# Finer-grained residual loads and earlier prefetch at the out-projection and FFN boundaries, with shared group-rstd semaphores and a plainer Parts container

A Trainium2 kernel in raw Bass, reviewed for correctness before it was run.

## The reference

~~~python
import jax, jax.numpy as jnp
from jax import lax
import numpy as np
D_MODEL = 1024
BATCH = 1
SEQ = 2048
DEPTH = 1
HEAD_DIM = D_MODEL // 16
N_ATTN_HEADS = 8
N_KV_HEADS = 2
GQA_GROUP = N_ATTN_HEADS // N_KV_HEADS
WINDOW = 128
BLOCK = 128
N_CONV_GROUPS = 4
CONV_WIDTH = N_CONV_GROUPS * HEAD_DIM
CONV_K = 3
N_MEM_HEADS = 4
N_MEM = 256
ATTN_WIDTH = N_ATTN_HEADS * HEAD_DIM
KV_WIDTH = N_KV_HEADS * HEAD_DIM
MEM_WIDTH = N_MEM_HEADS * HEAD_DIM
MIX_WIDTH = ATTN_WIDTH + CONV_WIDTH + MEM_WIDTH
IN_PROJ_WIDTH = ATTN_WIDTH + 2 * KV_WIDTH + 3 * CONV_WIDTH + MEM_WIDTH
SPLIT_POINTS = (
    ATTN_WIDTH,
    ATTN_WIDTH + KV_WIDTH,
    ATTN_WIDTH + 2 * KV_WIDTH,
    ATTN_WIDTH + 2 * KV_WIDTH + CONV_WIDTH,
    ATTN_WIDTH + 2 * KV_WIDTH + 2 * CONV_WIDTH,
    ATTN_WIDTH + 2 * KV_WIDTH + 3 * CONV_WIDTH,
)
D_FF = ((8 * D_MODEL // 3 + 255) // 256) * 256
EPS = 1e-6
NEG_INF = -1e30
kernel_name = "hymba_conv_swa_memory_hybrid"
def rms_norm(x, g):
    xf = x.astype(jnp.float32)
    y = xf * lax.rsqrt(jnp.mean(xf * xf, axis=-1, keepdims=True) + EPS)
    return (y * g.astype(jnp.float32)).astype(x.dtype)
def alibi_slopes():
    return jnp.asarray(2.0 ** (-8.0 * np.arange(1, N_ATTN_HEADS + 1) / N_ATTN_HEADS), dtype=jnp.float32)
def sliding_window_attention(q, k, v, sinks):
    B, S = q.shape[0], q.shape[1]
    nb = S // BLOCK
    qb = q.reshape(B, nb, BLOCK, N_KV_HEADS, GQA_GROUP, HEAD_DIM)
    def band(t):
        tb = t.reshape(B, nb, BLOCK, N_KV_HEADS, HEAD_DIM)
        prev = jnp.pad(tb[:, :-1], ((0, 0), (1, 0), (0, 0), (0, 0), (0, 0)))
        return jnp.concatenate([prev, tb], axis=2)
    kb, vb = band(k), band(v)
    scores = jnp.einsum('bnqhgd,bnkhd->bnhgqk', qb, kb).astype(jnp.float32) * (HEAD_DIM ** -0.5)
    q_idx = jnp.arange(BLOCK)[:, None]
    k_idx = jnp.arange(2 * BLOCK)[None, :]
    dist = q_idx + BLOCK - k_idx
    key_pos = jnp.arange(nb)[:, None] * BLOCK - BLOCK + jnp.arange(2 * BLOCK)[None, :]
    valid = ((dist >= 0) & (dist < WINDOW))[None] & (key_pos >= 0)[:, None, :]
    slopes = alibi_slopes().reshape(N_KV_HEADS, GQA_GROUP)
    bias = -slopes[:, :, None, None] * dist.astype(jnp.float32)
    scores = jnp.where(valid[None, :, None, None], scores + bias[None, None], NEG_INF)
    sink = jnp.broadcast_to(sinks.astype(jnp.float32).reshape(1, 1, N_KV_HEADS, GQA_GROUP, 1, 1),
                            scores.shape[:-1] + (1,))
    probs = jax.nn.softmax(jnp.concatenate([scores, sink], axis=-1), axis=-1)[..., :-1]
    out = jnp.einsum('bnhgqk,bnkhd->bnqhgd', probs.astype(v.dtype), vb)
    return out.reshape(B, S, ATTN_WIDTH)
def short_gated_conv(h, b_gate, c_gate, conv_w, conv_b):
    S = h.shape[1]
    u = c_gate * h
    u_pad = jnp.pad(u, ((0, 0), (CONV_K - 1, 0), (0, 0)))
    conv = sum(conv_w[j] * u_pad[:, j:j + S] for j in range(CONV_K)) + conv_b
    return b_gate * conv
def memory_cross_attention(q, mem_n, w_mem_kv, mem_q_norm, mem_k_norm):
    B, S = q.shape[0], q.shape[1]
    q = rms_norm(q.reshape(B, S, N_MEM_HEADS, HEAD_DIM), mem_q_norm)
    kv = mem_n @ w_mem_kv
    k, v = jnp.split(kv, 2, axis=-1)
    k = rms_norm(k.reshape(B, -1, N_MEM_HEADS, HEAD_DIM), mem_k_norm)
    v = v.reshape(B, -1, N_MEM_HEADS, HEAD_DIM)
    scores = jnp.einsum('bshd,bmhd->bhsm', q, k).astype(jnp.float32) * (HEAD_DIM ** -0.5)
    probs = jax.nn.softmax(scores, axis=-1)
    out = jnp.einsum('bhsm,bmhd->bshd', probs.astype(v.dtype), v)
    return out.reshape(B, S, MEM_WIDTH)
def hybrid_mixer(xn, mem_n, w_in, q_norm, k_norm, attn_sinks, conv_w, conv_b, w_mem_kv,
                 mem_q_norm, mem_k_norm, out_norm_attn, out_norm_conv, out_norm_mem, w_out):
    B, S = xn.shape[0], xn.shape[1]
    proj = xn @ w_in
    q_a, k_a, v_a, c_h, c_b, c_c, q_m = jnp.split(proj, SPLIT_POINTS, axis=-1)
    q_a = rms_norm(q_a.reshape(B, S, N_ATTN_HEADS, HEAD_DIM), q_norm)
    k_a = rms_norm(k_a.reshape(B, S, N_KV_HEADS, HEAD_DIM), k_norm)
    v_a = v_a.reshape(B, S, N_KV_HEADS, HEAD_DIM)
    attn_out = sliding_window_attention(q_a, k_a, v_a, attn_sinks)
    conv_out = short_gated_conv(c_h, c_b, c_c, conv_w, conv_b)
    mem_out = memory_cross_attention(q_m, mem_n, w_mem_kv, mem_q_norm, mem_k_norm)
    merged = jnp.concatenate([rms_norm(attn_out, out_norm_attn),
                              rms_norm(conv_out, out_norm_conv),
                              rms_norm(mem_out, out_norm_mem)], axis=-1)
    return merged @ w_out
def swiglu_ffn(xn, w_gate, w_up, w_down):
    return (jax.nn.silu(xn @ w_gate) * (xn @ w_up)) @ w_down
def setup_inputs(seed: int = 0) -> dict:
    key = jax.random.key(seed)
    ks = jax.random.split(key, 24)
    f32 = jnp.float32
    def normal(k, shape, scale):
        return jax.random.normal(k, shape, f32) * scale
    def gain(k, shape):
        return 1.0 + 0.05 * jax.random.normal(k, shape, f32)
    L = DEPTH
    return {
        "x": jax.random.normal(ks[0], (BATCH, SEQ, D_MODEL), f32),
        "mem": jax.random.normal(ks[1], (BATCH, N_MEM, D_MODEL), f32),
        "norm_mix": gain(ks[2], (L, D_MODEL)),
        "w_in": normal(ks[3], (L, D_MODEL, IN_PROJ_WIDTH), D_MODEL ** -0.5),
        "q_norm": gain(ks[4], (L, HEAD_DIM)),
        "k_norm": gain(ks[5], (L, HEAD_DIM)),
        "attn_sinks": normal(ks[6], (L, N_ATTN_HEADS), 0.5),
        "conv_w": normal(ks[7], (L, CONV_K, CONV_WIDTH), CONV_K ** -0.5),
        "conv_b": normal(ks[8], (L, CONV_WIDTH), 0.01),
        "norm_mem": gain(ks[9], (L, D_MODEL)),
        "w_mem_kv": normal(ks[10], (L, D_MODEL, 2 * MEM_WIDTH), D_MODEL ** -0.5),
        "mem_q_norm": gain(ks[11], (L, HEAD_DIM)),
        "mem_k_norm": gain(ks[12], (L, HEAD_DIM)),
        "out_norm_attn": gain(ks[13], (L, ATTN_WIDTH)),
        "out_norm_conv": gain(ks[14], (L, CONV_WIDTH)),
        "out_norm_mem": gain(ks[15], (L, MEM_WIDTH)),
        "w_out": normal(ks[16], (L, MIX_WIDTH, D_MODEL), MIX_WIDTH ** -0.5),
        "norm_ffn": gain(ks[17], (L, D_MODEL)),
        "w_gate": normal(ks[18], (L, D_MODEL, D_FF), D_MODEL ** -0.5),
        "w_up": normal(ks[19], (L, D_MODEL, D_FF), D_MODEL ** -0.5),
        "w_down": normal(ks[20], (L, D_FF, D_MODEL), D_FF ** -0.5),
    }
def reference(x, mem, norm_mix, w_in, q_norm, k_norm, attn_sinks, conv_w, conv_b, norm_mem,
              w_mem_kv, mem_q_norm, mem_k_norm, out_norm_attn, out_norm_conv, out_norm_mem,
              w_out, norm_ffn, w_gate, w_up, w_down):
    for l in range(DEPTH):
        xn = rms_norm(x, norm_mix[l])
        mem_n = rms_norm(mem, norm_mem[l])
        x = x + hybrid_mixer(xn, mem_n, w_in[l], q_norm[l], k_norm[l], attn_sinks[l], conv_w[l],
                             conv_b[l], w_mem_kv[l], mem_q_norm[l], mem_k_norm[l],
                             out_norm_attn[l], out_norm_conv[l], out_norm_mem[l], w_out[l])
        x = x + swiglu_ffn(rms_norm(x, norm_ffn[l]), w_gate[l], w_up[l], w_down[l])
    return x
_drawn_inputs = setup_inputs
def setup_inputs(seed=0):
    import zlib
    import numpy as np
    out = dict(_drawn_inputs(seed))
    spreads = {}
    factors = {'q_norm': 7.289,
     'conv_b': 8.0,
     'mem_q_norm': 2.907,
     'mem_k_norm': 3.21,
     'out_norm_conv': 3.128,
     'out_norm_mem': 3.131,
     'attn_sinks': 6.304,
     'out_norm_attn': 3.966,
     'norm_ffn': 3.467}
    for name, (base, spread) in spreads.items():
        noise = np.random.default_rng([zlib.crc32(name.encode()), seed]).standard_normal(out[name].shape)
        drawn = base * np.exp(spread * noise) if base else spread * noise
        out[name] = __import__('jax').numpy.asarray(drawn.astype(out[name].dtype))
    for name, factor in factors.items():
        out[name] = (out[name] * factor).astype(out[name].dtype)
    return out
~~~

## The kernel before

This version passed the check below.

Parts that the change does not touch are left out, as marked.

~~~python
from contextlib import ExitStack
import numpy as np
import concourse.bass as bass
from concourse import mybir
F32 = mybir.dt.float32
F32R = mybir.dt.float32r
ALU = mybir.AluOpType
ACT = mybir.ActivationFunctionType
AX_X = mybir.AxisListType.X
P = 128
D = 1024
DC = D // P
SEQ = 2048
TILES = SEQ // P
HD = 64
HEADS = 8
CONV_CH = 256
CC = CONV_CH // P
MEM = 256
MEM_HEADS = 4
MEM_W = MEM_HEADS * HD
UNITS = 6
SLOTS = 2 * UNITS
KEYS = 2 * P
QK = 512 + P + MEM_W
QK_HEADS = QK // HD
PROJ = 2 * QK
GROUP = 448
GROUPS = PROJ // GROUP
FF = 2816
PAIRS = FF // (2 * P)
HALF = SEQ // 2
HT = HALF // P
BANK = 512
EPS = 1e-6
MASKED = -1e30
ACT_SET = "natural_log_exp_and_others"
V0, H0, C0, B0 = 0, P, P + CONV_CH, P + 2 * CONV_CH
QG, KG, MQG, MKG, CW, CB, SINK, MEANS, EPS4, THREE, ONE, COLS = 0, 1, 2, 3, 4, 10, 12, 20, 23, 24, 25, 26
GROUP_CHUNKS = (range(0, 4), range(4, 6), range(6, 8))
def unit_heads(u):
    return 4 * (u % 2) + 2 * (u // 2) if u < 4 else 8 + 2 * (u - 4)
def unit_rows(u):
    e = u % 2
    return slice(HD * e, HD * e + HD)
class Parts:
    def __init__(self, **parts):
        self.__dict__.update(parts)
class Steps:
    def __init__(self, engine, semaphore, per):
        self.engine, self.semaphore, self.per, self.round, self.k = engine, semaphore, per, 0, 0
    def start(self, i):
        self.round, self.k = i, 0
    def then_wait(self, instruction):
        self.k += 1
        assert self.k <= self.per
        instruction.then_inc(self.semaphore, 1)
        self.engine.wait_ge(self.semaphore, self.round * self.per + self.k)
def three_passes(pe, out, wh, wl, xh, xl, start, stop):
    pe.matmul(out, wh, xh, start=start, stop=False)
    pe.matmul(out, wh, xl, start=False, stop=False)
    return pe.matmul(out, wl, xh, start=False, stop=stop)
def rsqrt_table(act, steps, z, ln, v4):
    steps.then_wait(act.activation(ln, v4, ACT.Ln))
    return act.activation(z, ln, ACT.Exp, scale=-0.5)
def rsqrt_newton(pool, steps, z, v4, t, three):
    steps.then_wait(pool.tensor_tensor(t, z, z, ALU.mult))
    steps.then_wait(pool.tensor_tensor(t, t, v4, ALU.mult))
    steps.then_wait(pool.tensor_tensor(t, three, t, ALU.subtract))
    return pool.tensor_tensor(z, z, t, ALU.mult)
def load_w_out(sp, o, c):
    if c >= 4:
        sp.wait_ge(o.wl_ready, c - 3)
    sp.dma_start(o.stage[c % 4], o.w_out[:, c, :]).then_inc(o.stage_in[c % 4], 16)
def high_w_out(act, o, c):
    act.wait_ge(o.stage_in[c % 4], 16 * (c // 4 + 1))
    act.activation(o.wh[:, c, :], o.stage[c % 4], ACT.Copy, scale=o.gains[:, c:c + 1]).then_inc(o.wh_ready, 1)
def low_w_out(dve, o, c):
    dve.wait_ge(o.wh_ready, c + 1)
    dve.scalar_tensor_tensor(out=o.wl[:, c, :], in0=o.stage[c % 4], scalar=o.gains[:, c:c + 1], in1=o.wh[:, c, :],
                             op0=ALU.mult, op1=ALU.subtract).then_inc(o.wl_ready, 1)
def load_mixed(sp, o, j):
    sp.dma_start(o.mt, o.mixed[j + o.first_tile]).then_inc(o.mt_in, 16)
def load_y(sp, o, part):
    tiles = slice(o.first_tile + 4 * part, o.first_tile + 4 * part + 4)
    sp.dma_start(o.y[:, 4 * part:4 * part + 4, :], o.x[tiles].rearrange("t p d -> p t d")).then_inc(o.y_in[part], 16)
def high_mixed(act, o, j):
    act.wait_ge(o.mt_in, 16 * j + 16)
    act.activation(o.mh[j % 2][:, :, :], o.mt, ACT.Copy).then_inc(o.mh_ready, 1)
def low_mixed(pool, o, j):
    pool.wait_ge(o.mh_ready, j + 1)
    pool.tensor_tensor(o.ml[j % 2][:, :, :], o.mt.rearrange("p (c q) -> p c q", c=DC), o.mh[j % 2][:, :, :],
                       ALU.subtract).then_inc(o.ml_ready, 1)
def group_table(act, o, shared):
    tiles = slice(o.first_tile, o.first_tile + HT)
    rsqrt_table(act, Steps(act, o.r_ln, 1), shared.rall[:, tiles, :], shared.tmp[:, tiles, :],
                shared.stats[:, tiles, :]).then_inc(o.r_table, 1)
def group_newton(pool, o, shared):
    tiles = slice(o.first_tile, o.first_tile + HT)
    pool.wait_ge(o.r_table, 1)
    rsqrt_newton(pool, Steps(pool, o.r_pool, 3), shared.rall[:, tiles, :], shared.stats[:, tiles, :],
                 shared.tmp[:, tiles, :], shared.three[:, tiles, :]).then_inc(o.r_ready, 1)
def mixer_phase(nc, block, sem, banks, d, mixed, shared, o):
    x, mem, cols, gain_mix, gain_mem, masks = d["x"], d["mem"], d["cols"], d["gain_mix"], d["gain_mem"], d["masks"]
    w_in, w_mem, ident_d = d["w_in"], d["w_mem"], d["ident"]
    gain, ident, stats = shared.gain, shared.ident, shared.stats
    place = ExitStack()
    def sb(name, shape, dt=F32):
        return place.enter_context(nc.sbuf_tensor(name, shape, dt))
    wh = sb("w_in_high", [P, DC, PROJ], F32R)
    wl = sb("w_in_low", [P, DC, PROJ], F32R)
    xt = sb("xt", [P, D])
    xs = sb("xs", [P, D])
    with nc.sbuf_tensor("early_tiles", [P, 2, D], F32) as early_tiles:
        pass
    xh = sb("x_high", [P, DC, P], F32R)
    xl = sb("x_low", [P, DC, P], F32R)
# ... lines 118 to 222 left out
    def _(sp):
        sp.dma_start(early[0], mem[0]).then_inc(early_in[0], 16)
        sp.dma_start(gain[:, :], gain_mem).then_inc(gain_mem_in, 16)
        sp.dma_start(region[:, 0:DC * 2 * MEM_W], w_mem).then_inc(w_mem_in, 16)
        for c in range(3):
            sp.dma_start(stage[c], w_in[:, c, :]).then_inc(stage_in[c], 16)
        sp.wait_ge(xs_ready, 2)
        sp.dma_start(gain[:, :], gain_mix).then_inc(gain_mix_in, 16)
        sp.dma_start(stage[3], w_in[:, 3, :]).then_inc(stage_in[3], 16)
        for c in range(4, DC):
            sp.wait_ge(wl_ready, c - 3)
            sp.dma_start(stage[c % 4], w_in[:, c, :]).then_inc(stage_in[c % 4], 16)
        sp.dma_start(xt[:, :], x[1]).then_inc(x_in, 16)
        sp.wait_ge(wl_ready, DC)
        sp.dma_start(mask[:, :, :], masks).then_inc(mask_in, 16)
        sp.dma_start(shared.out_gains[:, :], d["out_gain"]).then_inc(shared.out_gains_in, 16)
        def store(t):
            sp.wait_ge(mix_parts, 3 * t + 3)
            sp.dma_start(mixed[t], region2[:, D:2 * D]).then_inc(mix_out, 16)
        with sp.Fori(0, TILES - 2) as t:
            sp.wait_ge(xs_ready, t + 4)
            sp.dma_start(xt[:, :], x[t + 2]).then_inc(x_in, 16)
            store(t)
        store(TILES - 2)
        sp.wait_ge(proj_done, GROUPS * TILES)
        for c in range(4):
            load_w_out(sp, o, c)
        sp.wait_ge(mix_out, 16 * HT)
        load_mixed(sp, o, 0)
        sp.dma_start(gain[:, :], d["gain_ffn"]).then_inc(shared.gain_ffn_in, 16)
        for c in range(4, DC):
            load_w_out(sp, o, c)
        sp.wait_ge(o.ml_ready, 1)
        load_mixed(sp, o, 1)
        for part in range(2):
            load_y(sp, o, part)
        store(TILES - 1)
    @block.tensor
    def _(pe):
        def turn_x(i):
            pe.wait_ge(xs_ready, i + 1)
            for b in range(2):
                for c in range(4):
                    last = pe.transpose(turn[b][:, c * P:(c + 1) * P], xs[:, (4 * b + c) * P:(4 * b + c + 1) * P],
                                        ident[:, :])
                last.then_inc(x_turned, 1)
        def project(g, first=False):
            cols_g = slice(g * GROUP, (g + 1) * GROUP)
            for c in range(DC):
                if first:
                    pe.wait_ge(wl_ready, c + 1)
                last = three_passes(pe, proj[g % 2][:, 0:GROUP], xh[:, c, :], xl[:, c, :],
                                    wh[:, c, cols_g], wl[:, c, cols_g], c == 0, c == DC - 1)
            last.then_inc(proj_done, 1)
        def scores_of(u):
            for n in range(2):
                rows = unit_rows(u)
                if u < 4:
                    q, keys = qT[rows, 2 * (u // 2) + n, :], kT[rows, :]
                else:
                    q, keys = mqT[rows, n, :], kmT[rows, n, :]
                last = pe.matmul(sc[u % 2][:, n * KEYS:(n + 1) * KEYS], q, keys, start=True, stop=True)
# ... lines 285 to 416 left out
    def _(act):
        x_steps = Steps(act, act_x, 3)
        q_steps = Steps(act, act_q, 2)
        def x_rstd(i, before=None):
# ... lines 421 to 426 left out
            x_steps.start(i)
            x_steps.then_wait(act.activation(xs[:, :], xt[:, :] if before is None else before, ACT.Square,
                                             accum_out=ssq[:, :]))
            x_steps.then_wait(act.activation(xv[:, :], ssq[:, :], ACT.Identity, bias=small[:, EPS4:EPS4 + 1],
                                             scale=4.0 / D))
            rsqrt_table(act, x_steps, xr[:, :], xln[:, :], xv[:, :]).then_inc(xy_ready, 1)
        def q_rstd(i, n=QK_HEADS):
            act.wait_ge(qss_ready, i + 1)
            q_steps.start(i)
            q_steps.then_wait(act.activation(qv[:, 0:n], qss[:, 0:n], ACT.Identity, bias=small[:, EPS4:EPS4 + 1],
                                             scale=4.0 / HD))
            rsqrt_table(act, q_steps, qr[:, 0:n], qln[:, 0:n], qv[:, 0:n]).then_inc(qy_ready, 1)
        def split_x(t):
            for b in range(2):
# ... lines 441 to 478 left out
        def take_pT(t, u, first=False):
            act.wait_ge(p_turned, UNITS * t + u + 1)
            if not first:
                act.wait_ge(pv_done if u < 4 else mpv_done, t)
            h = unit_heads(u)
            to = pT[:, :, h:h + 2, :] if u < 4 else mpT[:, :, h - 8:h - 6, :]
            act.activation(to, turn[(u + 1) % 2][:, :].rearrange("p (b h q) -> p b h q", b=2, h=2),
                           ACT.Copy).then_inc(pT_ready, 1)
        def split_w(c):
            act.wait_ge(stage_in[c % 4], 16 * (c // 4 + 1))
            act.activation(wh[:, c, :], stage[c % 4], ACT.Copy).then_inc(wh_ready, 1)
        def tile(t, first=False, norm=True, final=False):
            nxt = t + 1
# ... lines 492 to 498 left out
            if final:
                act.wait_ge(shared.out_gains_in, 16)
                high_w_out(act, o, 0)
                high_w_out(act, o, 1)
# ... lines 503 to 523 left out
            if final:
                high_w_out(act, o, 5)
                act.wait_ge(stats_taken, HT)
                group_table(act, o, shared)
            else:
# ... lines 529 to 549 left out
        act.dma_start(small[:, :], cols).then_inc(small_in, 16)
        act.dma_start(ident[:, :], ident_d).then_inc(small_in, 16)
        act.dma_start(early[1], mem[1]).then_inc(early_in[1], 16)
        act.dma_start(early[2], x[0]).then_inc(early_in[2], 16)
# ... lines 554 to 588 left out
    def _(dve):
# ... lines 590 to 601 left out
        def low_w(c):
            dve.wait_ge(wh_ready, c + 1)
            dve.tensor_tensor(wl[:, c, :], stage[c % 4], wh[:, c, :], ALU.subtract).then_inc(wl_ready, 1)
        def head_sums(i, of, n=QK_HEADS):
            dve.wait_ge(q_squared, i + 1)
# ... lines 607 to 655 left out
        def take_stats(t):
            dve.wait_ge(stats_done, t + 1)
            dve.tensor_scalar(stats[:, t, :], matt[:, 0:3], 4 * EPS, None, ALU.add).then_inc(stats_taken, 1)
        def tile(t, first=False, norm=True, final=False):
            nxt = t + 1
# ... lines 661 to 674 left out
            if final:
                dve.wait_ge(shared.out_gains_in, 16)
                low_w_out(dve, o, 0)
            maxima(t, 3, first)
# ... lines 679 to 722 left out
    def _(pool):
# ... lines 724 to 732 left out
        def x_newton(i):
            pool.wait_ge(xy_ready, i + 1)
            x_steps.start(i)
            rsqrt_newton(pool, x_steps, xr[:, :], xv[:, :], xn2[:, :], small[:, THREE:THREE + 1]).then_inc(xr_ready, 1)
        def q_square(i, out, of):
            pool.tensor_tensor(out, of, of, ALU.mult).then_inc(q_squared, 1)
        def q_norm(i, of, n=QK_HEADS):
            pool.wait_ge(qy_ready, i + 1)
            q_steps.start(i)
            three = small[:, THREE:THREE + 1].to_broadcast([P, n])
            q_steps.then_wait(rsqrt_newton(pool, q_steps, qr[:, 0:n], qv[:, 0:n], qn2[:, 0:n], three))
            heads = of.rearrange("p (h d) -> p h d", d=HD)
            by = qr[:, 0:n].unsqueeze(2).to_broadcast([P, n, HD])
# ... lines 746 to 792 left out
        pool.memset(shared.three[:, :, :], 3.0)
        pool.memset(shared.eps4[:, :], 4 * EPS).then_inc(shared.consts_set, 1)
        pool.memset(uT[:, :, 0:2], 0.0).then_inc(hist_ready, 1)
        pool.memset(kT[:, 0:P], 0.0).then_inc(k_shifted, 1)
# ... lines 797 to 807 left out
        pool.memset(region[:, 0:HEADS * (KEYS + 1)], 0.0).then_inc(cleared, 1)
        pool.wait_ge(wl_ready, DC - 1)
        pool.tensor_copy(scores[:, :, KEYS], small[:, SINK:SINK + HEADS]).then_inc(sinks_set, 1)
        x_newton(3)
# ... lines 812 to 815 left out
        tile(0, first=True)
        with pool.Fori(1, TILES - 2) as t:
            tile(t)
        tile(TILES - 2, norm=False)
        tile(TILES - 1, norm=False, final=True)
        low_mixed(pool, o, 0)
        pool.wait_ge(shared.consts_set, 1)
        group_newton(pool, o, shared)
        square_mix(TILES - 1)
    final_steps.free_banks = {(0, 0): (proj_taken, GROUPS * TILES), (1, 0): (proj_taken, GROUPS * TILES),
                              (0, 1): (exp_ready, UNITS * TILES), (1, 1): (exp_ready, UNITS * TILES),
                              (0, 2): (mix_parts, 3 * TILES - 1), (1, 2): (stats_taken, TILES)}
    final_steps.slot1_free = (mix_parts, 3 * TILES - 1)
    final_steps.all_free = (mix_out, 16 * TILES)
    return final_steps
def out_resources(sem, half, d, mixed, tail, shared):
    n = half
    return Parts(
        half=half, first_tile=half * HT, w_out=d["w_out"], mixed=mixed, x=d["x"], gains=shared.out_gains,
        wh=tail.high.rearrange("p (c n) -> p c n", c=DC), wl=tail.low.rearrange("p (c n) -> p c n", c=DC),
        stage=[tail.raw[:, s * D:(s + 1) * D] for s in range(4)],
        mt=tail.raw[:, 4 * D:5 * D], ys=tail.raw[:, 5 * D:6 * D],
        mh=tail.mh, ml=tail.ml, y=tail.y,
        stage_in=[sem(f"o{n}_stage{s}_in") for s in range(4)],
        mt_in=sem(f"o{n}_mt_in"),
        y_in=[sem(f"o{n}_y{p}_in") for p in range(2)],
        wh_ready=sem(f"o{n}_wh_ready"),
        wl_ready=sem(f"o{n}_wl_ready"),
        mh_ready=sem(f"o{n}_mh_ready"),
        ml_ready=sem(f"o{n}_ml_ready"),
        r_ln=sem(f"o{n}_r_ln"), r_table=sem(f"o{n}_r_table"),
        r_pool=sem(f"o{n}_r_pool"), r_ready=sem(f"o{n}_r_ready"),
    )
def out_phase(nc, block, sem, banks, half, tail, shared, o, before):
    wh, wl, mh, ml, y, ys, xh, xl = o.wh, o.wl, o.mh, o.ml, o.y, o.ys, tail.xh, tail.xl
    ident, gain, rall = shared.ident, shared.gain, shared.rall
    ssq, yv, yln, yr, yn2 = (shared.y_small[:, k:k + 1] for k in range(5))
    ml_ready = o.ml_ready
    turn = banks[0:2]
    parts = [banks[2:8:2], banks[3:8:2]]
    LAST = HT - 1
    out_done = sem(f"out_done_{half}")
    last_done = sem(f"last_done_{half}")
    last_taken = sem(f"last_taken_{half}")
    y_ready = sem(f"y_ready_{half}")
    yy_ready = sem(f"yy_ready_{half}")
    yr_ready = sem(f"yr_ready_{half}")
    ys_ready = sem(f"ys_ready_{half}")
    y_turned = sem(f"y_turned_{half}")
    yh_ready = sem(f"yh_ready_{half}")
    yl_ready = sem(f"yl_ready_{half}")
    act_y, pool_y, dve_y = sem(f"act_y_{half}"), sem(f"pool_y_{half}"), sem(f"dve_y_{half}")
    final_steps = Parts(last_done=last_done, last_taken=last_taken, yl_ready=yl_ready, y_turned=y_turned,
                                  w_out_split=o.wl_ready)
    @block.sync
    def _(sp):
        with sp.Fori(2, HT) as j:
            sp.wait_ge(ml_ready, j)
            load_mixed(sp, o, j)
        if half == 0:
            sp.wait_ge(*before.all_free)
    @block.tensor
    def _(pe):
        def group(slot, n, g, first=False):
            if first:
                pe.wait_ge(*before.free_banks[n, g])
            for c in GROUP_CHUNKS[g]:
                if first and n == 0:
                    pe.wait_ge(o.wl_ready, c + 1)
                done = three_passes(pe, parts[n][g][:, :], mh[slot][:, c, :], ml[slot][:, c, :],
                                    wh[:, c, n * BANK:(n + 1) * BANK], wl[:, c, n * BANK:(n + 1) * BANK],
                                    c == GROUP_CHUNKS[g][0], c == GROUP_CHUNKS[g][-1])
            return done
        def project(slot, n, first=False):
            for g in range(3):
                done = group(slot, n, g, first)
            done.then_inc(out_done, 1)
        def turn_y(j, first=False):
            pe.wait_ge(ys_ready, j + 1)
            for b in range(2):
                if not first:
                    pe.wait_ge(yl_ready, 2 * j + b - 1)
                for c in range(4):
                    done = pe.transpose(turn[b][:, c * P:(c + 1) * P], ys[:, (4 * b + c) * P:(4 * b + c + 1) * P],
                                        ident[:, :])
                done.then_inc(y_turned, 1)
        def tile(j, slot, first=False):
            pe.wait_ge(ml_ready, j + 1)
            for n in range(2):
                pe.wait_ge(y_ready, 2 * j + n - 1)
                project(slot, n)
            turn_y(j - 1, first)
        pe.wait_ge(ml_ready, 1)
        project(0, 0, first=True)
        if half == 0:
            before.mean_squares()
        project(0, 1, first=True)
        tile(1, 1, first=True)
        with pe.Fori(1, HT // 2 - 1) as k:
            tile(2 * k, 0)
            tile(2 * k + 1, 1)
        tile(LAST - 1, 0)
        pe.wait_ge(ml_ready, LAST + 1)
        pe.wait_ge(y_ready, 2 * LAST)
        for g in range(3):
            group(1, 0, g)
            group(1, 1, g).then_inc(last_done, 1)
        turn_y(LAST - 1)
        final_steps.turn_y = lambda: turn_y(LAST)
    @block.scalar
    def _(act):
        y_steps = Steps(act, act_y, 3)
        def y_rstd(j):
            if j == LAST:
                act.wait_ge(last_taken, 3)
            else:
                act.wait_ge(y_ready, 2 * j + 2)
            if j:
                act.wait_ge(y_turned, 2 * j)
            y_steps.start(j)
            y_steps.then_wait(act.activation(ys, y[:, j, :], ACT.Square, accum_out=ssq))
            y_steps.then_wait(act.activation(yv, ssq, ACT.Identity, bias=shared.eps4[:, :], scale=4.0 / D))
            rsqrt_table(act, y_steps, yr, yln, yv).then_inc(yy_ready, 1)
        def high_y(j):
            for b in range(2):
                act.wait_ge(y_turned, 2 * j + b + 1)
                act.activation(xh[:, 4 * b:4 * b + 4, j * P:(j + 1) * P],
                               turn[b][:, :].rearrange("p (c q) -> p c q", c=4), ACT.Copy).then_inc(yh_ready, 1)
        if half:
            act.preload_act_table_set(ACT_SET)
            group_table(act, o, shared)
        act.wait_ge(shared.consts_set, 1)
        act.wait_ge(*before.slot1_free)
        high_mixed(act, o, 1)
        for j in range(LAST):
# ... lines 951 to 954 left out
            if j == 0:
                act.wait_ge(*before.all_free)
            if j < LAST - 1:
                high_y(j)
        final_steps.high_y, final_steps.y_rstd = high_y, y_rstd
    @block.vector
    def _(dve):
        y_steps = Steps(dve, dve_y, 4)
        def add(j, n, g):
            yn = y[:, j, n * BANK:(n + 1) * BANK]
            t = o.first_tile + j
            return dve.scalar_tensor_tensor(out=yn, in0=parts[n][g][:, :], scalar=rall[:, t, g:g + 1], in1=yn,
                                            op0=ALU.mult, op1=ALU.add)
        def add_groups(j):
            y_steps.start(j)
            for n in range(2):
                dve.wait_ge(out_done, 2 * j + n + 1)
                for g in range(2):
                    y_steps.then_wait(add(j, n, g))
                add(j, n, 2).then_inc(y_ready, 1)
        def add_last(g):
            dve.wait_ge(last_done, g + 1)
            add(LAST, 0, g)
            add(LAST, 1, g).then_inc(last_taken, 1)
            dve.wait_ge(last_taken, g + 1)
        def scale_y(j):
            dve.wait_ge(yr_ready, j + 1)
            dve.scalar_tensor_tensor(out=ys, in0=y[:, j, :], scalar=yr, in1=gain[:, :],
                                     op0=ALU.mult, op1=ALU.mult).then_inc(ys_ready, 1)
        def low_y(j):
            for b in range(2):
                dve.wait_ge(yh_ready, 2 * j + b + 1)
                part = slice(4 * b, 4 * b + 4)
                dve.tensor_tensor(xl[:, part, j * P:(j + 1) * P], turn[b][:, :].rearrange("p (c q) -> p c q", c=4),
                                  xh[:, part, j * P:(j + 1) * P], ALU.subtract).then_inc(yl_ready, 1)
        dve.wait_ge(o.r_ready, 1)
        dve.wait_ge(o.y_in[0], 16)
        if half == 0:
            dve.wait_ge(shared.gain_ffn_in, 16)
        for j in range(LAST):
            if j == 4:
                dve.wait_ge(o.y_in[1], 16)
            add_groups(j)
            scale_y(j)
            if j:
                low_y(j - 1)
        final_steps.add, final_steps.scale_y, final_steps.low_y = add_last, scale_y, low_y
    @block.gpsimd
    def _(pool):
        y_steps = Steps(pool, pool_y, 3)
        def y_norm(j):
            pool.wait_ge(yy_ready, j + 1)
            y_steps.start(j)
            rsqrt_newton(pool, y_steps, yr, yv, yn2, shared.three[:, 0, 0:1]).then_inc(yr_ready, 1)
        if half:
            group_newton(pool, o, shared)
        pool.wait_ge(*before.slot1_free)
        low_mixed(pool, o, 1)
        for j in range(HT):
            if j + 2 < HT:
                low_mixed(pool, o, j + 2)
            y_norm(j)
    return final_steps
def ffn_phase(nc, block, sem, banks, half, d, out, tail, shared, before, nxt):
    w_gu, w_down = d["w_gu"], d["w_down"]
    y, xh, xl = tail.y, tail.xh, tail.xl
    gu_raw = tail.raw[:, 0:4 * D].rearrange("p (c n) -> p c n", c=2)
    dn_raw = tail.raw[:, 4 * D:6 * D]
# ... lines 1023 to 1029 left out
    DOWNS = HT
# ... lines 1031 to 1043 left out
    stored = sem(f"stored_{half}")
    first_tile = half * HT
    all_downs = 2 * DOWNS * PAIRS
    @block.sync
    def _(sp):
        def load_gu(c, q):
            sp.dma_start(gu_raw[:, c, :], w_gu[q]).then_inc(gu_in[c], 16)
        sp.wait_ge(before.w_out_split, DC)
        load_gu(0, 0)
        load_gu(1, 1)
        sp.wait_ge(before.y_turned, 2 * HT)
        sp.dma_start(dn_raw, w_down[0]).then_inc(dn_in, 16)
        with sp.Fori(1, PAIRS) as p:
            for c in range(2):
                sp.wait_ge(gul_ready, 2 * p + c - 1)
                load_gu(c, 2 * p + c)
            sp.wait_ge(dnl_ready, p)
            sp.dma_start(dn_raw, w_down[p]).then_inc(dn_in, 16)
        if nxt:
            for c in range(4):
                if c % 2 == 0:
                    sp.wait_ge(gul_ready, 2 * PAIRS - 1 + c // 2)
                load_w_out(sp, nxt, c)
            sp.wait_ge(dnl_ready, PAIRS)
            load_mixed(sp, nxt, 0)
            for c in range(4, DC):
                load_w_out(sp, nxt, c)
            sp.wait_ge(nxt.ml_ready, 1)
            load_mixed(sp, nxt, 1)
        for k in range(HT):
            tb, j = k // 4, k % 4
            sp.wait_ge(y_added, all_downs - 2 * DOWNS + DOWNS * tb + 2 * j + 2)
            sp.dma_start(out[first_tile + k], y[:, k, :]).then_inc(stored, 16)
            if nxt and k % 4 == 3:
                sp.wait_ge(stored, 16 * (k + 1))
                load_y(sp, nxt, tb)
        sp.wait_ge(stored, 16 * HT)
    @block.tensor
    def _(pe):
        def unit(p, tb, c, wait_banks=True):
            n = 2 * tb + c
            pe.wait_ge(gul_ready, 2 * p + c + 1)
            if wait_banks:
                pe.wait_ge(hid_ready, 4 * p + n - 1)
            tokens = slice(tb * BANK, (tb + 1) * BANK)
            for k, to in enumerate((gate[c], up[c])):
                for dc in range(DC):
                    w = slice((k * DC + dc) * P, (k * DC + dc + 1) * P)
                    done = three_passes(pe, to[:, :], gu_h[:, c, w], gu_l[:, c, w], xh[:, dc, tokens], xl[:, dc, tokens],
                                        dc == 0, dc == DC - 1)
            done.then_inc(gu_done, 1)
        def down_block(p, tb, wait_banks=True):
            pe.wait_ge(dnl_ready, p + 1)
            pe.wait_ge(hl_ready, 4 * p + 2 * tb + 2)
            for g in range(DOWNS):
                j, n = g // 2, g % 2
                if wait_banks or g >= 4:
                    pe.wait_ge(y_added, 2 * DOWNS * p + DOWNS * tb + g - 3)
                cols = slice(n * BANK, (n + 1) * BANK)
                for c in range(2):
                    tok = slice(j * P, (j + 1) * P)
# ... lines 1105 to 1107 left out
        def pair(p):
# ... lines 1109 to 1113 left out
            down_block(p, 0)
        pe.wait_ge(before.yl_ready, HT)
        pe.wait_ge(before.last_taken, 1)
        unit(0, 0, 0, wait_banks=False)
        before.turn_y()
        pe.wait_ge(before.last_taken, 2)
        unit(0, 0, 1, wait_banks=False)
        pe.wait_ge(before.yl_ready, 2 * HT)
        unit(0, 1, 0)
        unit(0, 1, 1)
        pe.wait_ge(before.last_taken, 3)
        down_block(0, 0, wait_banks=False)
        with pe.Fori(1, PAIRS) as p:
# ... lines 1127 to 1129 left out
    def _(act):
        def high_gu(p, c, first=False):
            act.wait_ge(gu_in[c], 16 * p + 16)
            if not first:
                act.wait_ge(gu_done, 4 * p + c - 1)
            act.activation(gu_h[:, c, :], gu_raw[:, c, :], ACT.Copy).then_inc(guh_ready, 1)
        def high_down(p, first=False):
            act.wait_ge(dn_in, 16 * p + 16)
            if not first:
                act.wait_ge(down_done, 2 * DOWNS * p)
            act.activation(dn_h[:, :, :], dn_raw.rearrange("p (c n) -> p c n", c=2), ACT.Copy).then_inc(dnh_ready, 1)
        def hidden(p, tb, c, first=False):
            n = 2 * tb + c
            act.wait_ge(gu_done, 4 * p + n + 1)
            if not first:
                act.wait_ge(hid_ready, 4 * p + n)
            act.activation(act_g, gate[c][:, :], ACT.Silu).then_inc(silu_ready, 1)
            act.wait_ge(hid_ready, 4 * p + n + 1)
            act.activation(hid_h[:, tb, c, :], hid, ACT.Copy).then_inc(hh_ready, 1)
        def pair(p, first=False, final=False):
            hidden(p, 0, 0, first)
# ... lines 1151 to 1162 left out
            elif nxt:
                high_w_out(act, nxt, 2)
                high_w_out(act, nxt, 3)
                high_mixed(act, nxt, 0)
                act.wait_ge(down_done, all_downs - DOWNS)
                high_w_out(act, nxt, 4)
                act.wait_ge(down_done, all_downs)
                for k in range(5, DC):
                    high_w_out(act, nxt, k)
        act.wait_ge(before.last_done, 1)
        high_gu(0, 0, first=True)
        before.high_y(HT - 2)
# ... lines 1175 to 1183 left out
    def _(dve):
# ... lines 1185 to 1187 left out
        def low_down(p):
            dve.wait_ge(dnh_ready, p + 1)
            dve.tensor_tensor(dn_l[:, :, :], dn_raw.rearrange("p (c n) -> p c n", c=2), dn_h[:, :, :],
                              ALU.subtract).then_inc(dnl_ready, 1)
        def hidden(p, tb, c, first=False):
            n = 2 * tb + c
            dve.wait_ge(silu_ready, 4 * p + n + 1)
            if not first:
                dve.wait_ge(hl_ready, 4 * p + n)
            dve.tensor_tensor(hid, up[c][:, :], act_g, ALU.mult).then_inc(hid_ready, 1)
            dve.wait_ge(hh_ready, 4 * p + n + 1)
            dve.tensor_tensor(hid_l[:, tb, c, :], hid, hid_h[:, tb, c, :], ALU.subtract).then_inc(hl_ready, 1)
        def add_down(p, tb):
            for g in range(DOWNS):
                j, n = 4 * tb + g // 2, g % 2
                dve.wait_ge(down_done, 2 * DOWNS * p + DOWNS * tb + g + 1)
                yn = y[:, j, n * BANK:(n + 1) * BANK]
                dve.tensor_tensor(yn, down[g % 4][:, :], yn, ALU.add).then_inc(y_added, 1)
        def pair(p, first=False, final=False):
            hidden(p, 0, 0, first)
# ... lines 1208 to 1227 left out
        before.add(2)
        before.low_y(HT - 2)
        before.scale_y(HT - 1)
        low_gu(0, 1)
        before.low_y(HT - 1)
        low_down(0)
        pair(0, first=True)
        with dve.Fori(1, PAIRS - 1) as p:
            pair(p)
        pair(PAIRS - 1, final=True)
        if nxt:
            low_w_out(dve, nxt, 4)
        add_down(PAIRS - 1, 1)
        if nxt:
            for c in range(5, DC):
                low_w_out(dve, nxt, c)
    if nxt:
        @block.gpsimd
        def _(pool):
            low_mixed(pool, nxt, 0)
    banks_free = {(n, g): (hid_ready, 4 * PAIRS) for n in range(2) for g in range(2)}
    banks_free |= {(n, 2): (y_added, all_downs - 3 + n) for n in range(2)}
    return Parts(free_banks=banks_free, slot1_free=(hl_ready, 4 * PAIRS), all_free=(gu_done, 4 * PAIRS))
def tail_memory(nc):
    with ExitStack() as place:
        def sb(name, shape, dt=F32):
            return place.enter_context(nc.sbuf_tensor(name, shape, dt))
        t = Parts()
        t.high = sb("weights_high", [P, DC * D], F32R)[:, :]
        t.low = sb("weights_low", [P, DC * D], F32R)[:, :]
        t.raw = sb("weights_raw", [P, 6 * D])[:, :]
        t.y = sb("y", [P, HT, D])
        mh0, ml0, mh1 = (sb(name, [P, DC, P], F32R) for name in ("mixed_high0", "mixed_low0", "mixed_high1"))
        with nc.sbuf_tensor("silu_and_hidden", [P, 2, BANK], F32) as silu_and_hidden:
            t.silu_gate, t.hidden = silu_and_hidden[:, 0, :], silu_and_hidden[:, 1, :]
        ml1 = sb("mixed_low1", [P, DC, P], F32R)
        t.mh, t.ml = [mh0, mh1], [ml0, ml1]
        t.xh = sb("y_high", [P, DC, HALF], F32R)
        t.xl = sb("y_low", [P, DC, HALF], F32R)
    return t
def layer(nc, d, out):
    mixed = nc.dram_tensor("mixed", (TILES, P, D), F32, kind="Internal").ap()
    with ExitStack() as ctx:
        def sb(name, shape):
            return ctx.enter_context(nc.sbuf_tensor(name, shape, F32))
        def sem(name):
            return ctx.enter_context(nc.semaphore(name))
        shared = Parts(
            gain=sb("gain_row", [P, D]),
            ident=sb("ident", [P, P]),
            stats=sb("group_stats", [P, TILES, 3]),
            rall=sb("group_rstds", [P, TILES, 3]),
            tmp=sb("group_tmp", [P, TILES, 3]),
            three=sb("three", [P, TILES, 3]),
            eps4=sb("eps4", [P, 1]),
            y_small=sb("y_small", [P, 5]),
            out_gains=sb("out_gains", [P, DC]),
            consts_set=sem("consts_set"),
            out_gains_in=sem("out_gains_in"),
            gain_ffn_in=sem("gain_ffn_in"),
        )
        banks = [ctx.enter_context(nc.psum_tensor(f"bank{k}", [P, BANK], F32)) for k in range(8)]
        tail = tail_memory(nc)
        outs = [out_resources(sem, half, d, mixed, tail, shared) for half in range(2)]
        with nc.Block() as block:
            before = mixer_phase(nc, block, sem, banks, d, mixed, shared, outs[0])
            for half in range(2):
                before = out_phase(nc, block, sem, banks, half, tail, shared, outs[half], before)
                before = ffn_phase(nc, block, sem, banks, half, d, out, tail, shared, before, outs[1] if half == 0 else None)
def lay_out(i):
    def rows(a, *shape):
        return np.ascontiguousarray(a, dtype=a.dtype).reshape(shape)
    def by_partition(w):
        return np.ascontiguousarray(w.reshape(-1, P, w.shape[-1]).transpose(1, 0, 2))
    w_in = i["w_in"][0]
    heads = [h for j in range(4) for h in (j, 4 + j)]
# ... lines 1304 to 1343 left out
def kernel(**inputs):
# ... lines 1345 to 1348 left out
    aps = {n[3:]: nc.dram_tensor(n, a.shape, F32, kind="ExternalInput").ap() for n, a in arrays.items()}
    out = nc.dram_tensor("out", (TILES, P, D), F32, kind="ExternalOutput").ap()
# ... lines 1351 to 1353 left out
~~~

## The change

The residual `x` is now brought into `y` in four parts of two tiles per half instead of two parts of four, so the out-projection can start adding sooner. At the end of the first half's FFN the loads are interleaved with the output stores, and the third mixed tile is prefetched before the next phase's loop. The group-rstd semaphores are shared by both halves, which pays for the extra `y_in` semaphores. The last out-projection tile starts its first bank set as soon as that set is drained, and `Parts` objects are filled by assignment.

~~~diff
--- before.py
+++ after.py
@@ -43,10 +43,9 @@
 def unit_rows(u):
     e = u % 2
     return slice(HD * e, HD * e + HD)
 class Parts:
-    def __init__(self, **parts):
-        self.__dict__.update(parts)
+    pass
 class Steps:
     def __init__(self, engine, semaphore, per):
         self.engine, self.semaphore, self.per, self.round, self.k = engine, semaphore, per, 0, 0
     def start(self, i):
@@ -81,10 +80,10 @@
                              op0=ALU.mult, op1=ALU.subtract).then_inc(o.wl_ready, 1)
 def load_mixed(sp, o, j):
     sp.dma_start(o.mt, o.mixed[j + o.first_tile]).then_inc(o.mt_in, 16)
 def load_y(sp, o, part):
-    tiles = slice(o.first_tile + 4 * part, o.first_tile + 4 * part + 4)
-    sp.dma_start(o.y[:, 4 * part:4 * part + 4, :], o.x[tiles].rearrange("t p d -> p t d")).then_inc(o.y_in[part], 16)
+    tiles = slice(o.first_tile + 2 * part, o.first_tile + 2 * part + 2)
+    sp.dma_start(o.y[:, 2 * part:2 * part + 2, :], o.x[tiles].rearrange("t p d -> p t d")).then_inc(o.y_in[part], 16)
 def high_mixed(act, o, j):
     act.wait_ge(o.mt_in, 16 * j + 16)
     act.activation(o.mh[j % 2][:, :, :], o.mt, ACT.Copy).then_inc(o.mh_ready, 1)
 def low_mixed(pool, o, j):
@@ -92,15 +91,19 @@
     pool.tensor_tensor(o.ml[j % 2][:, :, :], o.mt.rearrange("p (c q) -> p c q", c=DC), o.mh[j % 2][:, :, :],
                        ALU.subtract).then_inc(o.ml_ready, 1)
 def group_table(act, o, shared):
     tiles = slice(o.first_tile, o.first_tile + HT)
-    rsqrt_table(act, Steps(act, o.r_ln, 1), shared.rall[:, tiles, :], shared.tmp[:, tiles, :],
-                shared.stats[:, tiles, :]).then_inc(o.r_table, 1)
+    steps = Steps(act, shared.r_ln, 1)
+    steps.start(o.half)
+    rsqrt_table(act, steps, shared.rall[:, tiles, :], shared.tmp[:, tiles, :],
+                shared.stats[:, tiles, :]).then_inc(shared.r_table, 1)
 def group_newton(pool, o, shared):
     tiles = slice(o.first_tile, o.first_tile + HT)
-    pool.wait_ge(o.r_table, 1)
-    rsqrt_newton(pool, Steps(pool, o.r_pool, 3), shared.rall[:, tiles, :], shared.stats[:, tiles, :],
-                 shared.tmp[:, tiles, :], shared.three[:, tiles, :]).then_inc(o.r_ready, 1)
+    pool.wait_ge(shared.r_table, o.half + 1)
+    steps = Steps(pool, shared.r_pool, 3)
+    steps.start(o.half)
+    rsqrt_newton(pool, steps, shared.rall[:, tiles, :], shared.stats[:, tiles, :],
+                 shared.tmp[:, tiles, :], shared.three[:, tiles, :]).then_inc(shared.r_ready, 1)
 def mixer_phase(nc, block, sem, banks, d, mixed, shared, o):
     x, mem, cols, gain_mix, gain_mem, masks = d["x"], d["mem"], d["cols"], d["gain_mix"], d["gain_mem"], d["masks"]
     w_in, w_mem, ident_d = d["w_in"], d["w_mem"], d["ident"]
     gain, ident, stats = shared.gain, shared.ident, shared.stats
@@ -256,8 +259,12 @@
         load_mixed(sp, o, 1)
         for part in range(2):
             load_y(sp, o, part)
         store(TILES - 1)
+        sp.wait_ge(o.ml_ready, 2)
+        load_mixed(sp, o, 2)
+        for part in range(2, 4):
+            load_y(sp, o, part)
     @block.tensor
     def _(pe):
         def turn_x(i):
             pe.wait_ge(xs_ready, i + 1)
@@ -829,24 +836,23 @@
     final_steps.all_free = (mix_out, 16 * TILES)
     return final_steps
 def out_resources(sem, half, d, mixed, tail, shared):
     n = half
-    return Parts(
-        half=half, first_tile=half * HT, w_out=d["w_out"], mixed=mixed, x=d["x"], gains=shared.out_gains,
-        wh=tail.high.rearrange("p (c n) -> p c n", c=DC), wl=tail.low.rearrange("p (c n) -> p c n", c=DC),
-        stage=[tail.raw[:, s * D:(s + 1) * D] for s in range(4)],
-        mt=tail.raw[:, 4 * D:5 * D], ys=tail.raw[:, 5 * D:6 * D],
-        mh=tail.mh, ml=tail.ml, y=tail.y,
-        stage_in=[sem(f"o{n}_stage{s}_in") for s in range(4)],
-        mt_in=sem(f"o{n}_mt_in"),
-        y_in=[sem(f"o{n}_y{p}_in") for p in range(2)],
-        wh_ready=sem(f"o{n}_wh_ready"),
-        wl_ready=sem(f"o{n}_wl_ready"),
-        mh_ready=sem(f"o{n}_mh_ready"),
-        ml_ready=sem(f"o{n}_ml_ready"),
-        r_ln=sem(f"o{n}_r_ln"), r_table=sem(f"o{n}_r_table"),
-        r_pool=sem(f"o{n}_r_pool"), r_ready=sem(f"o{n}_r_ready"),
-    )
+    o = Parts()
+    o.half, o.first_tile = half, half * HT
+    o.x, o.w_out, o.mixed, o.gains = d["x"], d["w_out"], mixed, shared.out_gains
+    o.wh, o.wl = (a.rearrange("p (c n) -> p c n", c=DC) for a in (tail.high, tail.low))
+    o.stage = [tail.raw[:, s * D:(s + 1) * D] for s in range(4)]
+    o.mt, o.ys = tail.raw[:, 4 * D:5 * D], tail.raw[:, 5 * D:6 * D]
+    o.mh, o.ml, o.y = tail.mh, tail.ml, tail.y
+    o.stage_in = [sem(f"o{n}_stage{s}_in") for s in range(4)]
+    o.mt_in = sem(f"o{n}_mt_in")
+    o.y_in = [sem(f"o{n}_y{p}_in") for p in range(HT // 2)]
+    o.wh_ready = sem(f"o{n}_wh_ready")
+    o.wl_ready = sem(f"o{n}_wl_ready")
+    o.mh_ready = sem(f"o{n}_mh_ready")
+    o.ml_ready = sem(f"o{n}_ml_ready")
+    return o
 def out_phase(nc, block, sem, banks, half, tail, shared, o, before):
     wh, wl, mh, ml, y, ys, xh, xl = o.wh, o.wl, o.mh, o.ml, o.y, o.ys, tail.xh, tail.xl
     ident, gain, rall = shared.ident, shared.gain, shared.rall
     ssq, yv, yln, yr, yn2 = (shared.y_small[:, k:k + 1] for k in range(5))
@@ -864,13 +870,14 @@
     y_turned = sem(f"y_turned_{half}")
     yh_ready = sem(f"yh_ready_{half}")
     yl_ready = sem(f"yl_ready_{half}")
     act_y, pool_y, dve_y = sem(f"act_y_{half}"), sem(f"pool_y_{half}"), sem(f"dve_y_{half}")
-    final_steps = Parts(last_done=last_done, last_taken=last_taken, yl_ready=yl_ready, y_turned=y_turned,
-                                  w_out_split=o.wl_ready)
+    final_steps = Parts()
+    final_steps.last_done, final_steps.last_taken, final_steps.w_out_split = last_done, last_taken, o.wl_ready
+    final_steps.y_turned, final_steps.yl_ready = y_turned, yl_ready
     @block.sync
     def _(sp):
-        with sp.Fori(2, HT) as j:
+        with sp.Fori(3, HT) as j:
             sp.wait_ge(ml_ready, j)
             load_mixed(sp, o, j)
         if half == 0:
             sp.wait_ge(*before.all_free)
@@ -915,11 +922,12 @@
             tile(2 * k, 0)
             tile(2 * k + 1, 1)
         tile(LAST - 1, 0)
         pe.wait_ge(ml_ready, LAST + 1)
-        pe.wait_ge(y_ready, 2 * LAST)
         for g in range(3):
+            pe.wait_ge(y_ready, 2 * LAST - 1)
             group(1, 0, g)
+            pe.wait_ge(y_ready, 2 * LAST)
             group(1, 1, g).then_inc(last_done, 1)
         turn_y(LAST - 1)
         final_steps.turn_y = lambda: turn_y(LAST)
     @block.scalar
@@ -986,15 +994,14 @@
                 dve.wait_ge(yh_ready, 2 * j + b + 1)
                 part = slice(4 * b, 4 * b + 4)
                 dve.tensor_tensor(xl[:, part, j * P:(j + 1) * P], turn[b][:, :].rearrange("p (c q) -> p c q", c=4),
                                   xh[:, part, j * P:(j + 1) * P], ALU.subtract).then_inc(yl_ready, 1)
-        dve.wait_ge(o.r_ready, 1)
-        dve.wait_ge(o.y_in[0], 16)
+        dve.wait_ge(shared.r_ready, half + 1)
         if half == 0:
             dve.wait_ge(shared.gain_ffn_in, 16)
         for j in range(LAST):
-            if j == 4:
-                dve.wait_ge(o.y_in[1], 16)
+            if j % 2 == 0:
+                dve.wait_ge(o.y_in[j // 2], 16)
             add_groups(j)
             scale_y(j)
             if j:
                 low_y(j - 1)
@@ -1065,19 +1072,26 @@
                     sp.wait_ge(gul_ready, 2 * PAIRS - 1 + c // 2)
                 load_w_out(sp, nxt, c)
             sp.wait_ge(dnl_ready, PAIRS)
             load_mixed(sp, nxt, 0)
-            for c in range(4, DC):
+            for c in range(4, 6):
                 load_w_out(sp, nxt, c)
             sp.wait_ge(nxt.ml_ready, 1)
             load_mixed(sp, nxt, 1)
-        for k in range(HT):
-            tb, j = k // 4, k % 4
-            sp.wait_ge(y_added, all_downs - 2 * DOWNS + DOWNS * tb + 2 * j + 2)
-            sp.dma_start(out[first_tile + k], y[:, k, :]).then_inc(stored, 16)
-            if nxt and k % 4 == 3:
-                sp.wait_ge(stored, 16 * (k + 1))
-                load_y(sp, nxt, tb)
+        for tb in range(2):
+            for j in range(4):
+                sp.wait_ge(y_added, all_downs - 2 * DOWNS + DOWNS * tb + 2 * j + 2)
+                sp.dma_start(out[first_tile + 4 * tb + j], y[:, 4 * tb + j, :]).then_inc(stored, 16)
+            if nxt:
+                if tb == 0:
+                    for c in range(6, DC):
+                        load_w_out(sp, nxt, c)
+                else:
+                    sp.wait_ge(nxt.ml_ready, 2)
+                    load_mixed(sp, nxt, 2)
+                for part in range(2 * tb, 2 * tb + 2):
+                    sp.wait_ge(stored, 16 * (2 * part + 2))
+                    load_y(sp, nxt, part)
         sp.wait_ge(stored, 16 * HT)
     @block.tensor
     def _(pe):
         def unit(p, tb, c, wait_banks=True):
@@ -1246,9 +1260,11 @@
         def _(pool):
             low_mixed(pool, nxt, 0)
     banks_free = {(n, g): (hid_ready, 4 * PAIRS) for n in range(2) for g in range(2)}
     banks_free |= {(n, 2): (y_added, all_downs - 3 + n) for n in range(2)}
-    return Parts(free_banks=banks_free, slot1_free=(hl_ready, 4 * PAIRS), all_free=(gu_done, 4 * PAIRS))
+    final_steps = Parts()
+    final_steps.free_banks, final_steps.slot1_free, final_steps.all_free = banks_free, (hl_ready, 4 * PAIRS), (gu_done, 4 * PAIRS)
+    return final_steps
 def tail_memory(nc):
     with ExitStack() as place:
         def sb(name, shape, dt=F32):
             return place.enter_context(nc.sbuf_tensor(name, shape, dt))
@@ -1271,22 +1287,23 @@
         def sb(name, shape):
             return ctx.enter_context(nc.sbuf_tensor(name, shape, F32))
         def sem(name):
             return ctx.enter_context(nc.semaphore(name))
-        shared = Parts(
-            gain=sb("gain_row", [P, D]),
-            ident=sb("ident", [P, P]),
-            stats=sb("group_stats", [P, TILES, 3]),
-            rall=sb("group_rstds", [P, TILES, 3]),
-            tmp=sb("group_tmp", [P, TILES, 3]),
-            three=sb("three", [P, TILES, 3]),
-            eps4=sb("eps4", [P, 1]),
-            y_small=sb("y_small", [P, 5]),
-            out_gains=sb("out_gains", [P, DC]),
-            consts_set=sem("consts_set"),
-            out_gains_in=sem("out_gains_in"),
-            gain_ffn_in=sem("gain_ffn_in"),
-        )
+        shared = Parts()
+        shared.gain = sb("gain_row", [P, D])
+        shared.ident = sb("ident", [P, P])
+        shared.stats = sb("group_stats", [P, TILES, 3])
+        shared.rall = sb("group_rstds", [P, TILES, 3])
+        shared.tmp = sb("group_tmp", [P, TILES, 3])
+        shared.three = sb("three", [P, TILES, 3])
+        shared.eps4 = sb("eps4", [P, 1])
+        shared.y_small = sb("y_small", [P, 5])
+        shared.out_gains = sb("out_gains", [P, DC])
+        shared.consts_set = sem("consts_set")
+        shared.out_gains_in = sem("out_gains_in")
+        shared.gain_ffn_in = sem("gain_ffn_in")
+        shared.r_ln, shared.r_table = sem("r_ln"), sem("r_table")
+        shared.r_pool, shared.r_ready = sem("r_pool"), sem("r_ready")
         banks = [ctx.enter_context(nc.psum_tensor(f"bank{k}", [P, BANK], F32)) for k in range(8)]
         tail = tail_memory(nc)
         outs = [out_resources(sem, half, d, mixed, tail, shared) for half in range(2)]
         with nc.Block() as block:
~~~

## The check

The check is the build for the chip, then a run in the instruction-level simulator with its race detector on. The run must end, and the outputs must be finite and agree with the reference within bounds. The ways it can end:

A. it passes
B. a data race: two accesses to the same memory (SBUF, PSUM or DRAM) that nothing orders, a PSUM bank conflict among them
C. a semaphore race: a wait that different increments can meet, or an increment or clear that is not ordered with a wait and can change what the wait sees
D. deadlock or hang: instructions wait on each other for ever, whether the build finds the cycle, the simulator stops, or the run times out
E. NaN or inf turns up in an output or on the way
F. wrong values: finite, but they differ from the reference by more than the check allows
G. a read of memory that was never written or still holds another tile's data, or an access out of bounds
H. the build refuses the kernel: no space, an operand or instruction that the hardware rules do not allow, or a check of the builder such as low-precision accumulation
I. the chip stops the program with an error

## The review, before the run

**Stores against reloads of `y` (FFN of half 0, sync engine).** This is the riskiest place. Each `tb` issues four stores, `sp.dma_start(out[first_tile + 4 * tb + j], y[:, 4 * tb + j, :]).then_inc(stored, 16)`. Only then does it run `sp.wait_ge(stored, 16 * (2 * part + 2))` before `load_y(sp, nxt, part)` overwrites two of those tiles.
- `tb = 0`, part 0: the wait is for 32, while four stores worth 64 have been issued.
- `tb = 0`, part 1: the wait is for 64, the full total.
- `tb = 1`, part 2: the wait is for 96, while 128 has been issued.
- `tb = 1`, part 3: the wait is for 128, the full total.

The waits for 32 and 96 mean to say "the first two stores of this group are done". The semaphore cannot say that. Stores 2 and 3, or pieces of all four, can make up 32 while store 0 still reads `y[:, 0, :]`. The Trainium skill's page "DMA: Bandwidth & Descriptors" states that completion is not FIFO per issuing engine. It also says two DMAs in flight on one semaphore can satisfy a wait meant for the earlier one.

No other wait orders the pair. `load_w_out` for c = 6 and 7 waits on `wl_ready`, and `nxt.ml_ready` concerns the mixed tiles.

The old code waited for `16 * (k + 1)` at k = 3 and 7, always everything issued. The other shown DMA semaphores that are waited on part-way keep one transfer in flight: `stage_in[c % 4]`, `gu_in[c]`, `dn_in`, `mt_in` and `y_in[part]`. `stored` is now the exception.

**Shared group semaphores.** `r_ln` has one step per half and waits for 1, then 2. `r_pool` has three and waits for 1..3, then 4..6. `r_table` and `r_ready` wait for `half + 1`. Each is incremented by a single in-order engine. Safe.

**`y_in`.** DVE waits on `y_in[j // 2]` at j = 0, 2, 4, 6. Tile 7 lies in part 3, already waited for at j = 6. Each semaphore gets one load of 16. Safe.

**Mixer end.** Parts 2 and 3 of `y` load later than before, at a point that holds all earlier waits, so the overlaid mixer memory is no worse off. `load_mixed(sp, o, 2)` follows `ml_ready` 2, which implies both the ACT and Pool reads of `mt`. The loop now starts at 3, so no tile is skipped or loaded twice.

**Deadlock in the FFN.** Loads 4 and 5 still precede the stores, so `low_w_out(dve, nxt, 4)` can run before `add_down(PAIRS - 1, 1)`. Loads 6 and 7 need `wl_ready` 3 and 4, which formerly came before any store. The wait for `nxt.ml_ready` 2 needs ACT past `high_w_out` 7 and its group table, then Pool's `low_mixed` 1. All of their inputs are issued by then. No cycle.

**Last out-projection tile.** `y_ready` reaches 13 when tile 6 has drained `parts[0]` and 14 when it has drained `parts[1]`. The new waits, 2·7−1 = 13 and 2·7 = 14, match. The two sets use different banks (2, 4, 6 and 3, 5, 7), so PE and DVE do not collide.

**Build.** The visible `Parts(...)` keyword calls are converted. The semaphore count is unchanged: four pairs become four shared, and `y_in` grows by two per half. Shapes and rearranges follow the two-tile slice.

**Numerics.** The arithmetic and its order are unchanged.

The least trusted place is the partial wait on `stored`. A detector that treats DMA completions as unordered should report the wait itself, ahead of or instead of the overwrite of `y`. If it treats one queue as FIFO, the kernel passes.

A 18%, B 12%, C 63%, D 3%, E 0%, F 1%, G 1%, H 2%, I 0%.

Forecast: C

## The result

The version failed with a semaphore race.

~~~text
SemaphoreRace: SP (I-2910) waits for semaphore $225 stored_0 >= 32, which can be met by SP (I-2898) (incremented it to 16), SP (I-2900) (incremented it to 32) and also by SP (I-2902) (incremented it to 48), SP (I-2904) (incremented it to 64): on hardware the wait may pass after either.
~~~

## The repair

A later version passed the same check. Against the failing version:

~~~diff
--- before.py
+++ after.py
@@ -1082,20 +1082,20 @@
                 sp.wait_ge(y_added, all_downs - 2 * DOWNS + DOWNS * tb + 2 * j + 2)
                 sp.dma_start(out[first_tile + 4 * tb + j], y[:, 4 * tb + j, :]).then_inc(stored, 16)
             if nxt:
                 if tb == 0:
                     for c in range(6, DC):
                         load_w_out(sp, nxt, c)
                 else:
                     sp.wait_ge(nxt.ml_ready, 2)
                     load_mixed(sp, nxt, 2)
+                sp.wait_ge(stored, 16 * (4 * tb + 4))
                 for part in range(2 * tb, 2 * tb + 2):
-                    sp.wait_ge(stored, 16 * (2 * part + 2))
                     load_y(sp, nxt, part)
         sp.wait_ge(stored, 16 * HT)
     @block.tensor
     def _(pe):
         def unit(p, tb, c, wait_banks=True):
             n = 2 * tb + c
             pe.wait_ge(gul_ready, 2 * p + c + 1)
             if wait_banks:
                 pe.wait_ge(hid_ready, 4 * p + n - 1)
~~~

## Why

**The fault.** In the FFN of half 0, the sync engine issues four stores in a row for each `tb`, all on one semaphore: `sp.dma_start(out[first_tile + 4 * tb + j], y[:, 4 * tb + j, :]).then_inc(stored, 16)`. Only afterwards, for each part, does it run `sp.wait_ge(stored, 16 * (2 * part + 2))` and reload two of the stored tiles with `load_y(sp, nxt, part)`.

For `tb = 0`, part 0, the wait is for 16 · (0 + 2) = 32. By then the four stores of that group are issued, worth 64, and no instruction between two stores waits on `stored`. The line means "tiles 0 and 1 have been stored", but a count of 32 does not name those two stores.

**How the message follows.** The message lists increments of `stored_0` to 16, 32, 48 and 64. These are the first four increments, so they are the four stores of `tb = 0`. The semaphore is that of half 0, the only half for which `nxt` is set. The only wait in that group whose value is 32 is part 0's.

The intended increments are those of the first two stores. The checker also counts the third and fourth, since nothing makes them land after the wait.

The next wait, for 64, equals everything issued and is sound. With `tb = 1`, part 2 waits for 96 with 128 issued, which has the same shape. Part 3 waits for 128, the full total.

**Why the earlier version passed.** There `sp.wait_ge(stored, 16 * (k + 1))` ran only at k = 3 and k = 7. It asked for 64 with four stores issued and for 128 with eight. Each wait asked for all that had been issued, so no subset could meet it.

**The repair.** It adds one line, `sp.wait_ge(stored, 16 * (4 * tb + 4))`, ahead of the part loop, and removes the per-part wait. The new values are 64 for `tb = 0` and 128 for `tb = 1`, again all that has been issued.

Both loads of the group then follow the completion of all four stores. This orders the reads of `y` before the overwrite, so it is a cure and does not merely quiet the checker. The price is that the first load of each group can no longer start after two stores. The two-tile parts and the four `y_in` semaphores of each half stay.

The printed repair changes nothing else. The shared `r_ln`, `r_table`, `r_pool` and `r_ready`, the prefetch of the third mixed tile, the split `y_ready` waits on the tensor engine and the reworked `Parts` are all in the version that passed. They have nothing to do with the fault.

A semaphore per pair of stores would also make the early waits meaningful and keep the finer overlap, if enough semaphores are left. Not run.

**Not settled.** The message names only the wait for 32. Whether the wait for 96 would have been reported next was not run. Nor do the runs show whether a data race on `y` would have been reported, or whether wrong values would have come out.

## On a chip

The early pass of the wait is real by the Trainium skill's DMA page: up to 16 engines each post their own increments, so eight engines done with all four stores already make 32 while the other eight have finished none. Whether `y` would then be spoiled is not shown, because the reload may run behind the store on the same engine and ring for the same partitions, and no chip run is given.

## The review in hindsight

The review was right in both place and letter. The deciding step was to set each wait against what had been issued, "the wait is for 32, while four stores worth 64 have been issued", and then to conclude "Stores 2 and 3, or pieces of all four, can make up 32". That is the tool's message almost number for number. It also picked out the wait for 96 and explained why the old waits at k = 3 and 7 were sound.

One supporting claim went beyond what the printed lines show: "The other shown DMA semaphores that are waited on part-way keep one transfer in flight", ending with "`stored` is now the exception". The list leaves out `sp.wait_ge(mix_out, 16 * HT)`. By that line 14 stores from the loop and `store(TILES - 2)` have been issued, worth 240, against a wait for 128.

The lines that would order those stores are not among those printed. The versions before and after the fault pass with that line, so it did not mislead the forecast, but the claim was not checked for every semaphore.

## What to carry to other kernels

When a change splits one wait on a DMA semaphore into several smaller ones, compare each value with the total that can have been issued on that semaphore by then, from any queue. If more can have been issued than the wait asks for, and nothing held the later transfers back until the earlier ones had completed, the count does not say which transfers finished. Wait for the full issued amount, or do not issue the later transfers until after the wait. The DMA page's own advice is a semaphore for each slot in flight.
